# A change to a kernel

A Trainium2 kernel in raw Bass. Each change is traced through the code before it is run; then its result is given, and at the end why.

## The inputs

From the reference program:

~~~python
D_MODEL = 1024
BATCH = 1
SEQ = 512
DEPTH = 1
HEAD_DIM = 64
NA_HEADS = 8
NA_WIDTH = NA_HEADS * HEAD_DIM
NA_ROWS = 8
NA_COLS = 16
GRID_W = 64
DIL_PAIRS = ((128, 1), (512, 4), (2048, 16))
NB_GROUPS = len(DIL_PAIRS)
NB_HEADS_PER_GROUP = 4
NB_HEADS = NB_GROUPS * NB_HEADS_PER_GROUP
NB_WIDTH = NB_HEADS * HEAD_DIM
ALIBI_MAX_EXP = 8.0
LOCAL_QBLOCK = 64
D_FF = 2816
N_IN = 3 * NA_WIDTH + 3 * NB_WIDTH + 2 * D_MODEL
NORM_EPS = 1e-6
ATTN_SCALE = HEAD_DIM ** -0.5
DEPTH_2 = 2
PLE_DIM = 256
ROPE_THETA = 10000.0
EPS = 1e-6
NEG_INF = -1e30
A_HEADS = 8
A_KV_GROUPS = 2
A_CMP_LEN = 32
A_CMP_STRIDE = 16
A_CMP_HIDDEN = 256
A_SEL_LEN = 64
A_TOPK = 16
A_WINDOW = 512
A_Q_CHUNK = 128
A_FORCE_BONUS = 1e4
B_HEADS = 8
B_KV_HEADS = 2
B_WINDOW = 128
B_BLOCK = 128
C_HEADS = 8
C_Q_RANK = 256
C_KV_RANK = 256
C_NOPE = 64
C_ROPE = 32
C_V = 64
C_Q_BLOCK = 128
D_FF_2 = int(math.ceil(8 * D_MODEL / 3 / 256)) * 256
A_Q = A_HEADS * HEAD_DIM
A_KV = A_KV_GROUPS * HEAD_DIM
def setup_inputs(seed=0):
    out = dict(first_inputs(seed))
    for name, value in second_inputs(seed + 1).items():
        if name != "x":
            out[name + "_2"] = value
    return out
def setup_inputs(seed=0):
    import zlib
    import numpy as np
    out = dict(_drawn_inputs(seed))
    spreads = {}
    factors = {'ffn2_post_g': 3.46,
     'mix_norm_2': 4.234,
     'a_cmp_pos_k_2': 8.0,
     'b_sinks_2': 8.0,
     'c_q_norm_2': 8.0,
     'c_kv_norm_2': 8.0,
     'ple_norm_2': 7.033}
    for name, (base, spread) in spreads.items():
        noise = np.random.default_rng([zlib.crc32(name.encode()), seed]).standard_normal(out[name].shape)
        drawn = base * np.exp(spread * noise) if base else spread * noise
        out[name] = jnp.asarray(drawn.astype(out[name].dtype))
    for name, factor in factors.items():
        out[name] = (out[name] * factor).astype(out[name].dtype)
    return out
~~~

## The kernel

This version passes the check below. Parts that the changes do not touch are left out, as marked.

~~~python
from contextlib import ExitStack
import numpy as np
import concourse.bass as bass
from concourse import mybir
F32 = mybir.dt.float32
F32R = mybir.dt.float32r
I32 = mybir.dt.int32
ALU = mybir.AluOpType
ACT = mybir.ActivationFunctionType
AX = mybir.AxisListType.X
T = 512
DM = 1024
KC = 8
FF = 2816
FC = 22
EPS = 1e-6
NEG = -1e30
BIG = 3e38
BASE = 16512
K = 1024
# ... lines 21 to 35 left out
NRAW, NSPL, NMISC, NSWAP = 3, 4, 12, 4
# ... lines 37 to 39 left out
    def then_inc(self, *a):
        return self
    def wait_ge(self, *a):
        return self
    def matmul(self, *a, **k):
        return self
# ... lines 46 to 53 left out
    def tensor_tensor(self, *a, **k):
        return self
    def tensor_scalar(self, *a, **k):
        return self
# ... lines 58 to 76 left out
    def wait_ge(self, *events):
        for ev in events:
            if ev is None or (self.dry and not isinstance(ev, list)):
                continue
            if isinstance(ev, list):
                self.wait_ge(*ev)
                continue
            for sem, v in self.at[ev]:
                if v > self.met.get(sem, 0):
                    self.met[sem] = v
                    self.eng.wait_ge(self.sems[sem], v)
    def then_inc(self, ins, sem, *events):
        self.count[sem] += 1
        for ev in events:
            self.at[ev] = [(sem, self.count[sem])]
        return ins.then_inc(self.sems[sem], 1)
# ... lines 93 to 95 left out
    def __init__(self, bufs, oldest=False):
        self.bufs = bufs
        self.given = [0] * len(bufs) if oldest else None
        self.gives = 0
        self.free = [[] for _ in bufs]
        self.n = 0
        self.out = set()
    def take(self):
        while self.n % len(self.bufs) in self.out:
            assert len(self.out) < len(self.bufs)
            self.n += 1
        if self.given:
            self.n = min((k for k in range(len(self.bufs)) if k not in self.out), key=lambda k: self.given[k])
        i = self.n % len(self.bufs)
        self.n += 1
        self.out.add(i)
        return i, self.bufs[i], self.free[i]
    def give(self, i, *events):
        self.free[i] = list(events)
        self.gives += 1
        if self.given:
            self.given[i] = self.gives
        self.out.remove(i)
class Plan:
# ... lines 120 to 135 left out
        self.split_to = -1
# ... lines 137 to 140 left out
    def step(self, kind, **k):
        k["kind"], k["n"] = kind, len(self.steps)
        self.steps.append(k)
        return k["n"]
# ... lines 145 to 149 left out
    def landing(self, sem):
        self.landed[sem] = self.landed.get(sem, 0) + 16
        ev = ("land", sem, self.landed[sem])
        self.at[ev] = [(sem, self.landed[sem])]
        return ev
# ... lines 155 to 157 left out
        before = ("land", sem, self.landed[sem]) if sem in self.landed else None
# ... lines 159 to 173 left out
        self.xT = t([128, KC, T], 0)
# ... lines 175 to 180 left out
        self.gn = t([128, len(GAINS), KC], o)
        self.gcn = t([128, 8], o + 416)
        self.gh = t([128, 2, KC], o + 448)
        self.ones = t([128, 128], o + 512)
        self.acc = t([128, T], o + 1024)
        self.rstd = t([128, T], o + 3 * K)
        self.st = t([128, 256], o + 5 * K)
        self.tmp = Ring([t([128, T], o + (6 + 2 * i + 2 * (i > 5)) * K) for i in range(7)])
        assert o + 22 * K + BASE <= 229368
        self.Sr = Ring([t([128, T], RA + (78 + 2 * i) * K) for i in range(5)] + [t([128, T], o + 18 * K)])
        banks = [self.nc.alloc_psum_tensor(f"bk{i}", [128, T], F32) for i in range(8)]
        self.PB = Ring(banks[0:4])
        self.OB = Ring(banks[4:8], oldest=True)
        self.half = self.st[:, 240:248]
        self.vt = self.st[:, 232:240]
        self.nv = self.st[:, 248:256]
        self.acc_free = None
        self.acc_tok = None
        self.last_square = None
        self.v_free = None
        self.v_tok = None
        self.rf_tok = None
        self.nv_tok = None
        self.oT_free = None
    def unit(self, name, m, c0, n, ahead=2):
        u = len(self.units)
        self.units.append((name, m, c0, n))
        self.split_to = max(self.split_to, u + ahead)
        return u, self.spl[u % NSPL][:, 0, 0:n], self.spl[u % NSPL][:, 1, 0:n]
    def stream(self, ahead, on=("act", "dve")):
        u = len(self.units) - 1
        self.step("stream", load_to=u + ahead + 2, split_to=u + ahead, on=on)
    def dense(self, parts, xs, M=128, ring=None):
        b, bank, bt = (ring or self.PB).take()
# ... lines 215 to 221 left out
    def abreast(self, names, xs, cut=1):
# ... lines 223 to 249 left out
    def square_in(self, src, first, *t, on="pool"):
        if first:
            n = self.step("square", src=src, q=None, f=self.acc_free, t=list(t))
            return (n, "a"), (n, "a")
        i, q, f = self.tmp.take()
        n = self.step("square", src=src, q=q, f=f, t=list(t), acc_t=self.acc_tok, on=on)
        if on == "sums":
            self.last_square = (i, q, (n, "a"))
            return self.acc_tok, (n, "a")
        self.tmp.give(i, (n, "p"))
        return (n, "p"), (n, "a")
    def rms(self, width, tok, dst, free, n=4, squares=(), summed=None):
        got, held = [], []
        summed = [] if summed is None else summed
        def first():
            b, bank, bt = self.PB.take()
            late, self.last_square = (None if squares else self.last_square), None
            s = self.step("var", bank=bank, bt=bt, tok=tok, cols=n, width=width, v_free=self.v_free,
                          accs=squares or [[self.acc]], late=late and late[1:])
            if late:
                self.tmp.give(late[0], (s, "pe"))
            summed.append((s, "pe"))
            if not squares:
                self.acc_free = (s, "pe")
            held.append((b, bank, (s, "d")))
            self.sums_bank = held[-1]
            self.v_tok = (s, "p")
        def second(nv=0, dst=dst, at=0):
            b, bank, bt = held.pop() if held else self.PB.take()
            s = self.step("rstd", bank=bank, bt=bt, dst=dst, free=free, v=self.v_tok, nv=nv, at=at, behind=None)
            self.v_free = [(s, "pe"), (s, "nv")] if nv else (s, "pe")
            self.PB.give(b, (s, "a"))
            got.append((s, "a"))
            return s, bank
        return first, second, got
# ... lines 285 to 290 left out
        first, second, got = self.rms(DM, self.acc_tok, self.rstd[:], self.vec_now(), n=n)
# ... lines 292 to 319 left out
    def embed(self, l, m0, ps_at, w_at, free, raw_at=None):
        ps = self.tile([128, 2, 2, T], ps_at, F32R)
        ws = self.tile([128, 2, 2, 2, 256], w_at, F32R)
        raw, ready, sums = [], [], {}
# ... lines 324 to 346 left out
            n = self.step("dense", bank=bank[:], bt=bt, parts=[(None, tiles)], load_to=-1, split_to=-1)
# ... lines 348 to 357 left out
    def postnorm(self, gain, ft, xt, gi, product, store, n=4):
        first, second, got = self.rms(DM, self.acc_tok, self.rstd[:], self.vec_now())
        self.stream(4, on=("act",))
# ... lines 361 to 363 left out
        self.stream(4, on=("dve",))
# ... lines 365 to 393 left out
        free = self.now()
# ... lines 395 to 540 left out
    def gates(self, name, ms, H, sooner=()):
# ... lines 542 to 560 left out
            n = self.step("dense", bank=bank[:], bt=bt, parts=[(u, tiles[2 * k:2 * k + 2])], load_to=u + 4, split_to=u + 2,
                          first=k == 0, last=k == 3)
# ... lines 563 to 590 left out
        for half in (0, 1):
# ... lines 592 to 612 left out
    def project(self, name, m, xs, dst, free, view=lambda a: a, M=128):
        return self.evacuate(self.PB, *self.dense([(name, m, 0, list(range(8)))], xs, M), dst, free, view=view, M=M)
    def evacuate(self, ring, b, bank, tok, dst, free, view=lambda a: a, M=128):
# ... lines 616 to 625 left out
    def tokens_first(self, name, ncol, per, xs, dst, free, toks_of=None, nk=8, by=None):
# ... lines 627 to 629 left out
        for k0 in range(0, nk, per):
            u, wh, wl = self.unit(name, 0, k0 * ncol, per * ncol)
            ws = []
            for j in range(per):
                xh, xl, xt = xs(k0 + j)
# ... lines 635 to 643 left out
    def go(self):
        D, tile, RA = self.D, self.tile, self.RA
        tmp, PB, OB, st = self.tmp, self.PB, self.OB, self.st
# ... lines 647 to 650 left out
        xt = [self.landing(f"x{c}") for c in range(KC)]
# ... lines 652 to 654 left out
        self.one_tok, self.half_tok, self.gh_tok = ("one", "half", "gh")
        b, bank, _ = OB.take()
# ... lines 657 to 659 left out
        for c in range(KC):
            ht.append(self.gained(0, c, xt[c]))
            if c in START:
# ... lines 663 to 669 stand in the diff
        post, ft = self.add_post(free)
        fetch, halves, product, store = self.embed(0, 0, 40 * K, 32 * K, free)
        self.down("f1_d", FC, xs, post, early=True, at=((2, fetch), (4, halves)))
        xt, ht = self.postnorm(lambda c: self.gh[:, 0, c:c + 1], ft, xt, 2, product, store)
        H = self.hs(ht)
        fr = self.now()
# ... lines 676 to 708 left out
        for h in range(8):
            for qt in range(4):
# ... lines 711 to 715 left out
                def done(t, es, h=h, qt=qt):
# ... lines 717 to 722 left out
                na_us.append(dict(
                    half=h % 2, most=2, w=256, q=lambda h=h, qt=qt, p0=p0: qa[p0:p0 + 64, h // 2, qt * 128:(qt + 1) * 128],
# ... lines 725 to 727 left out
                    scale=0.125, nm=nm(qt * 8 + h), sm=sm(qt * 8 + h), open=opn, done=done,
# ... lines 729 to 736 left out
        fr = self.now()
# ... lines 738 to 748 left out
        for g in range(3):
# ... lines 750 to 769 left out
            for t, hh in order:
# ... lines 771 to 793 left out
                us.append(dict(
                    half=hh % 2, most=4, w=(b - a) * 128,
# ... lines 796 to 800 left out
                    vt=lambda v_t=v_t: v_t, o=lambda t=t, hh=hh, obk=obk: head_out(obk[t][1], hh),
                    sms=dil_cols(S_SM, t, hh), rss=dil_cols(S_RS, t, hh), ot=lambda t=t, obk=obk: obk[t][2]))
            back = [lambda: there.extend(self.gate_back("ga", m) for m in range(2))]
# ... lines 804 to 808 left out
        def sums(n=n):
# ... lines 810 to 812 left out
        fr = self.now()
# ... lines 814 to 831 left out
        free = self.now()
# ... lines 833 to 835 left out
        xt, ht = self.postnorm(lambda c: self.gn[:, 3, c:c + 1], ft, xt, 4, product, store)
        xs = self.ffn("f2", ht, wide=2)
        free = self.now()
        post, ft = self.add_post(free)
        fetch, halves, product, store = self.embed(1, 0, 40 * K, 32 * K, free)
        self.down("f2_d", FC, xs, post, early=True, at=((2, fetch), (4, halves)))
# ... lines 842 to 866 stand in the diff
        rp = self.st[:, 0:63]
        z = (self.step("zero", dst=rp, t=self.now()), "d")
        z = self.load(rp[:, 16:47], D["rpb"], z)
# ... lines 870 to 872 left out
    def rope_tables(self):
# ... lines 874 to 884 left out
        done = []
# ... lines 886 to 903 left out
    def merge(self, mg, fr, branches, group, hooks=None, view=None, there=()):
        toks = [None] * KC
        back = Ring([self.tile([128, T], self.RA + (80 + 2 * i) * K) for i in range(4)])
        back.free = [[fr] for _ in range(4)]
        order = [(m0, n, m) for m0 in range(0, KC, group) for n in range(len(branches)) for m in range(m0, m0 + group)]
        got = []
        def fetch(j):
            if j < len(order):
                _, n, m = order[j]
# ... lines 913 to 944 left out
    def rope(self, bank, b, tok, parts, cs, sn, tr, free, normed=False, then=None, later=False, done=None, rows=(0, 128)):
# ... lines 946 to 955 left out
        before = ("land", sem, self.landed[sem]) if sem in self.landed else None
        r0, r1 = rows
        pairs = [(slice(r0, r1, 2), slice(r0 + 1, r1, 2)), (slice(r0 + 1, r1, 2), slice(r0, r1, 2))]
        for _ in pairs:
# ... lines 960 to 976 left out
    def layer(self, L, xt, ht):
        D, tile, RA = self.D, self.tile, self.RA
        tmp, PB, OB, st = self.tmp, self.PB, self.OB, self.st
        nm, sm, columns, cn = self.nm, self.sm, self.columns, self.cn
        H = self.hs(ht)
        fr = self.now()
        s_ = str(L)
# ... lines 984 to 1026 left out
        def roped(name, m, dst, fr=fr, then=None):
            b, bank, tok = self.dense([(name, m, 0, list(range(8)))], H)
            res = []
            def fn():
                if not rr_t:
                    turned_tables()
                parts = dst if then is not None else [(dst, 0, 128)]
# ... lines 1034 to 1067 left out
        def heads_in(m, later=False, between=None):
            width = 256 if m % 2 else 384
            u, wh, wl = self.unit("cup" + s_, m, 0, 2 * width)
            res = []
            for n, x in ((1, 1), (0, 0), (0, 2))[:width // 128]:
                b, bank, bt = PB.take()
                tiles = []
                for c in range(2):
# ... lines 1076 to 1082 stand in the diff
            def turning():
                places = to_place[m // 2] = []
                def rotated(d):
                    for f in places:
                        f(d)
                    places[:] = [d]
                b, bank, tok = res[2]
                self.rope(bank, b, tok, [(pe[m // 2], 0, 128)], rt_[:, 2, :], rt_[:, 3, :], r_t[2:4], [fr, idle], later=later,
                          done=rotated)
            got = []
            for R, (b, bank, tok) in ((kf, res[0]), (qf, res[1])):
                took = [R[j].take() for j in range(2)]
                w = []
                if later and R is qf:
                    k = self.step("rows", dst=[took[j][1][64 * j:64 * j + 64, :] for j in range(2)],
                                  src=[bank[64 * j:64 * j + 64, :] for j in range(2)],
                                  t=[tok, took[0][2], took[1][2], fr, idle])
                    w = [(k, "d")] * 2
                for j in range(2 - len(w)):
                    k = self.step("copied", dst=took[j][1][64 * j:64 * j + 64, :], src=bank[64 * j:64 * j + 64, :],
                                  t=[tok, took[j][2], fr, idle])
# ... lines 1104 to 1109 stand in the diff
            qt2 = []
            def place(d):
                rows = ((32, 64), (0, 96))[m % 2]
                k = self.step("rows", dst=[tq[1 - j][1][32 + 32 * j:64 + 32 * j, :] for j in range(2)],
                              src=[pe[m // 2][rows[j]:rows[j] + 32, :] for j in range(2)],
# ... lines 1115 to 1132 left out
        for h, qt in [(hp + 4 * j, qt) for hp in range(4) for qt in (0, 2, 1, 3) for j in range(2)]:
# ... lines 1134 to 1143 left out
            def done(t, es, h=h, qt=qt):
# ... lines 1145 to 1160 left out
        fr = self.now()
# ... lines 1162 to 1173 left out
        for qt in range(4):
            for h in range(8):
# ... lines 1176 to 1180 left out
                def done(tok, es, qt=qt, h=h):
# ... lines 1182 to 1190 left out
                us.append(dict(
                    half=h // 4, most=4 if qt == 0 else 2, w=(qt + 1 - a) * 128,
# ... lines 1193 to 1198 left out
                    vt=lambda: v_t, o=lambda qt=qt, h=h: half_out(obk[qt][1], h), extra=extra,
                    sms=columns(S_SM, qt * 8 + h, 1), rss=columns(S_RS, qt * 8 + h, 1), ot=lambda qt=qt: obk[qt][2]))
        k2 = [tile([128, 2, 2, 560], RA + int(o_ * K), F32R) for o_ in (32, 52)]
        w2 = tile([128, 2, 192], RA + 41 * K)
# ... lines 1203 to 1205 left out
        def keys(kv, fr):
# ... lines 1207 to 1214 left out
                kt2[kv].extend(w_)
                return w_[0] + w_[1]
            if kv == 0:
# ... lines 1218 to 1223 stand in the diff
                tmp.give(i, *put(r_, d))
            for g in range(2):
                for p0, sh in ((0, 0), (64, 1)):
# ... lines 1227 to 1231 left out
        fr = self.now()
# ... lines 1233 to 1238 left out
        def squeeze(kv, half):
# ... lines 1240 to 1242 left out
            for j4 in (2 * half, 2 * half + 1):
                u, wh, wl = self.unit("cw1" + s_, kv, j4 * 1024, 1024)
                ws = []
                for jj in range(4):
                    j = j4 * 4 + jj
                    xh, xl = (k2[kv][:, p, :, :].rearrange("p g t -> p (g t)")[:, 2 * j:2 * j + 1089:16] for p in range(2))
# ... lines 1249 to 1256 left out
            def flip():
                i2, yy, f2 = tmp.take()
                b2, bank2, bt2 = OB.take()
                k = self.step("gelu", t=(c, "a"), bank=bank2, bt=bt2,
                              hb=st[:, 160 + 2 * kv:162 + 2 * kv], x=xx, y=yy, f2=f2,
                              h=hids[kv][:].rearrange("p c g n -> p c (g n)")[:, :, 0:69], free=fr)
                OB.give(b2, (k, "b", 1))
                tmp.give(i, (k, "d"))
                tmp.give(i2, (k, "d"))
                hid_t.append((k, "d"))
# ... lines 1267 to 1284 left out
        b, bank, bt = OB.take()
# ... lines 1286 to 1291 left out
        def crossing(hs, last):
            return self.step("cmp_cross", banks=[g[1] for g in got], bts=[g[2] for g in got], qq=qq, qt_=list(qt_), kcm=kcm,
                             kc_t=kc_t, dst=cross, hs=hs, last=last)
        crossing((2, 3, 0), False)
# ... lines 1296 to 1305 stand in the diff
        sg = tile([128, 4, 24], RA + 45 * K)
        sgs = tile([128, 4, 24], RA + 55 * K)
        n = self.step("gates", sg=sg, sgs=sgs, src=va[:, :, 384:408], t=[fr2, v_t])
# ... lines 1309 to 1314 left out
        for qt in range(4):
            for kind in range(2):
                for h in range(8):
# ... lines 1318 to 1352 left out
                    def later(qt=qt, kind=kind, h=h, f_=cmp_scores):
# ... lines 1354 to 1357 left out
                    def done(tok, es, qt=qt, kind=kind, h=h):
# ... lines 1359 to 1382 left out
        fr = self.now()
# ... lines 1384 to 1400 left out
        post, xt, ht = residual(7 + 3 * L, xt)
# ... lines 1402 to 1404 left out
        post, xt, ht = residual(8 + 3 * L, xt)
        self.down("f3" + s_ + "_d", FC, xs, post)
        self.factor()
        H = self.hs(ht)
        fr = self.now()
        if L == 0:
            fetch, halves, product, store = self.embed(1, 4, RA, RA + 8 * K, fr, raw_at=RA + 16 * K)
        new, back, due, ht = [], {}, [], []
        if L == 1:
            self.goal, self.goal_t = tile([128, KC, T], RA), []
        def squares():
            for f in due:
                f()
            due.clear()
# ... lines 1419 to 1422 left out
        def gate(m, bg, gb, tg):
            i, s, f = tmp.take()
            io, o, to = back[m]
            k = self.step("gated", g=gb, tg=tg, o=o, to=to, s=s, f=f, r=self.rf_tok, sum=None)
            PB.give(bg, (k, "g"))
            tmp.give(io, (k, "o"))
            n = self.step("ple", m=m, s=s, t=[(k, "o"), xt[m]])
# ... lines 1430 to 1436 stand in the diff
                                  scale=self.gn[:, 12, m:m + 1])
                    self.goal_t.append((k, "a"))
# ... lines 1439 to 1446 stand in the diff
            if L == 0 and m == 5:
                halves()
            squares()
            if L == 0 and m == KC - 1:
                for j in range(4):
                    product(j)
                ht = [self.gained(9, c, list(new[c]), tg) for c in range(3)]
            if self.factor_due:
                self.late.append(lambda a=(m, bg, gb, tg): gate(*a))
# ... lines 1456 to 1464 stand in the diff
            xt = [[a, b] for a, b in zip(xt, ht)]
            for j in range(4):
                store(j)
            self.factor()
        return xt, ht
# ... lines 1470 to 1487 left out
    src = bank[0:4, 0:256].rearrange("p (k c) -> p k c", k=2)
# ... lines 1489 to 1491 left out
def tensor(e, P):
    pe = e.eng
    def three(o, wh, wl, xh, xl, start, stop):
        pe.matmul(o, wh, xh, start=start, stop=False)
        pe.matmul(o, wh, xl, start=False, stop=False)
        return pe.matmul(o, wl, xh, start=False, stop=stop)
    for s in P.steps:
        kind, n = s["kind"], s["n"]
        if kind == "here":
            e.here((n, "pe"))
        elif kind == "idle_products":
            e.wait_ge(P.one_tok)
            for _ in range(12):
                pe.matmul(s["bank"], P.ones[:], P.ones[:], start=True, stop=True)
        elif kind == "dense":
            e.wait_ge(s["bt"])
            for i, (u, tiles) in enumerate(s["parts"]):
                if u is not None:
                    e.wait_ge(("hi", u), ("lo", u))
                for j, (wh, wl, xh, xl, xt) in enumerate(tiles):
                    e.wait_ge(xt)
                    end = j == len(tiles) - 1
                    last = end and s.get("last", True)
                    ins = three(s["bank"], wh, wl, xh, xl, i == 0 and j == 0 and s.get("first", True),
# ... lines 1516 to 1521 stand in the diff
                u, *planes = s["us"][k][c // per]
                xh, xl, xt = s["xs"][c]
                e.wait_ge(("hi", u), ("lo", u), xt, s["bts"][k])
                wh, wl = (w[:, c % per * 128:(c % per + 1) * 128] for w in planes)
                ins = three(s["banks"][k][:], wh, wl, xh, xl, c == 0, c == KC - 1)
                if c == KC - 1:
                    e.then_inc(ins, "sums", ("used", u), (n, "pe", k))
                elif c % per == per - 1:
                    e.then_inc(ins, "sums", ("used", u))
        elif kind == "tokens":
            u = s["u"]
            e.wait_ge(("hi", u), ("lo", u))
            for i, w in enumerate(s["ws"]):
                e.wait_ge(w["xt"])
                first, last = w["k"] == 0, w["k"] == s["nk"] - 1
                for t in range(4):
                    e.wait_ge(s["bts"][t])
# ... lines 1539 to 1542 left out
                    if t == 3 and i == len(s["ws"]) - 1:
                        e.then_inc(ins, "sums", ("used", u), (n, "pe", t))
                    elif last:
                        e.then_inc(ins, "sums", (n, "pe", t))
        elif kind == "var":
            e.wait_ge(s["bt"], s["tok"], P.one_tok)
# ... lines 1549 to 1560 left out
            e.then_inc(ins, "stats", (n, "pe"))
        elif kind == "flip":
            e.wait_ge(*s["bts"], P.c_tok)
# ... lines 1564 to 1641 left out
        elif kind == "cmp_v":
# ... lines 1643 to 1646 left out
            e.then_inc(ins, "stats", (n, "pe"))
        elif kind == "cmp_cross":
            e.wait_ge(*s["bts"], s["kc_t"])
# ... lines 1650 to 1672 left out
        elif kind == "cmp_value":
            e.wait_ge(s["bt"], s["t"], s["vc_t"])
# ... lines 1675 to 1679 left out
def scalar(e, P):
    act = e.eng
    def halves(s):
        while e.parted <= min(s["split_to"], len(P.units) - 1):
# ... lines 1684 to 1688 left out
            e.then_inc(act.copy(P.spl[u % NSPL][:, 0, 0:n], P.raw[u % NRAW][:, 0:n]), "halves", ("hi", u))
            e.parted += 1
    for s in P.steps:
# ... lines 1692 to 1698 stand in the diff
                halves(s)
        elif kind == "tokens":
            halves(s)
# ... lines 1702 to 1710 left out
        elif kind == "gain":
            e.wait_ge(s["t"], P.g_tok)
            gi, c = s["gi"], s["c"]
            e.then_inc(act.activation(P.hT[:, 0, c, :], P.xT[:, c, :], ACT.Copy, scale=P.gn[:, gi, c:c + 1]), "acts", (n, "a"))
# ... lines 1715 to 1724 left out
        elif kind == "swiglu":
            for w in s["ws"]:
                e.wait_ge((n, "g", w["j"]), w["fe"])
                e.then_inc(act.activation(w["e"][:], w["s"][:], ACT.Tanh, scale=0.5), "acts", (n, "t", w["j"]))
            for w in s["ws"]:
                e.wait_ge((n, "p", w["j"]), s["free"])
                e.then_inc(act.copy(w["hi"], w["s"][:]), "acts", (n, "a", w["j"]))
        elif kind == "split":
            e.wait_ge(s["t"])
            e.then_inc(act.copy(s["hi"], s["src"]), "acts", (n, "a"))
        elif kind == "score":
            for j, b in enumerate(s["bs"]):
                for i, w in enumerate(b["ws"]):
                    S = b["S"][:, w["at"]:w["at"] + w["w"]]
                    e.wait_ge((n, "m", j, i))
                    e.then_inc(act.activation(S, S, ACT.Exp, bias=w["nm"], scale=-1.0, accum_out=w["sm"]), "exps", (n, "e", j, i))
# ... lines 1741 to 1777 left out
        elif kind == "copied":
            e.wait_ge(s["t"])
            e.then_inc(act.activation(s["dst"], s["src"], ACT.Square if s.get("square") else ACT.Copy, scale=s.get("scale", 1.0)),
                       "acts", (n, "a"))
        elif kind == "leave":
            e.wait_ge(s["v"], s["done"], s["f"])
            e.then_inc(act.activation(s["rows"][:, 0, :], s["banks"][0][:], ACT.Copy, scale=P.vt[:, s["t"]:s["t"] + 1]),
                       "acts", (n, 0))
        elif kind == "gelu":
            e.wait_ge((n, "y"))
            y = s["y"][:, 0:140].rearrange("p (c n) -> p c n", c=2)[:, :, 0:69]
            e.then_inc(act.activation(y, y, ACT.Tanh, scale=0.7978845608028654), "acts", (n, "t"))
        elif kind == "cmp_cross":
            if s["last"]:
                e.wait_ge((n, "pe", 0))
                e.then_inc(act.copy(s["dst"][:, 0, :], s["banks"][0][:]), "acts", (n, "a"))
# ... lines 1794 to 1801 left out
        elif kind == "gates":
            e.wait_ge(s["t"])
            e.then_inc(act.activation(s["sg"][:], s["src"], ACT.Tanh, scale=0.5), "acts", (n, "a"))
# ... lines 1805 to 1808 left out
def vector(e, P):
    dve = e.eng
    def rests(s):
        while e.parted <= min(s["split_to"], len(P.units) - 1):
            u = e.parted
            n = P.units[u][3]
            e.wait_ge(("hi", u))
            hi, lo = (P.spl[u % NSPL][:, p, 0:n] for p in range(2))
            e.then_inc(dve.tensor_tensor(lo, P.raw[u % NRAW][:, 0:n], hi.bitcast(F32), ALU.subtract), "rests", ("lo", u))
            e.parted += 1
    def vec(ins, *events):
        return e.then_inc(ins, "vecs", *events)
    for s in P.steps:
        kind, n = s["kind"], s["n"]
        if kind == "here":
            e.here((n, "dve"))
        elif kind == "begin":
            vec(dve.memset(P.ones[:], 1.0), P.one_tok)
            vec(dve.memset(P.half, -0.5), P.half_tok)
# ... lines 1828 to 1834 stand in the diff
                rests(s)
        elif kind == "square":
            if s["q"] is not None and s["on"] == "dve":
                e.wait_ge((n, "a"), s["acc_t"])
                vec(dve.tensor_tensor(P.acc[:], P.acc[:], s["q"][:], ALU.add), (n, "p"))
        elif kind == "gain":
            gi, c = s["gi"], s["c"]
            e.wait_ge((n, "a"), s["t"], s["low"], P.g_tok)
            vec(dve.scalar_tensor_tensor(P.hT[:, 1, c, :], P.xT[:, c, :], P.gn[:, gi, c:c + 1], P.hT[:, 0, c, :].bitcast(F32),
                                         ALU.mult, ALU.subtract), (n, "d"))
        elif kind == "var":
# ... lines 1846 to 1851 stand in the diff
                vec(dve.tensor_copy(P.nv[:, 0:s["nv"]], P.vt[:, 0:s["nv"]]), (n, "nv"))
        elif kind == "by_rstd":
            e.wait_ge(s["r"], s["t"])
            vec(dve.tensor_tensor(s["dst"], s["src"], s.get("rs", P.rstd[0:s["dst"].shape[0], :]), ALU.mult), (n, "d"))
# ... lines 1856 to 1862 left out
        elif kind == "swiglu":
            for w in s["ws"]:
                e.wait_ge(w["tg"], w["f"], s["r"])
# ... lines 1866 to 1877 left out
                vec(dve.tensor_tensor(w["lo"], w["s"][:], w["hi"].bitcast(F32), ALU.subtract), (n, "d", w["j"]))
        elif kind == "split":
            e.wait_ge((n, "a"), s["t"])
            vec(dve.tensor_tensor(s["lo"], s["src"], s["hi"].bitcast(F32), ALU.subtract), (n, "d"))
        elif kind == "score":
            for j, b in enumerate(s["bs"]):
                e.wait_ge((n, "pe", j), b["f"])
                for i, w in enumerate(b["ws"]):
                    c, k = w["at"], w["w"]
                    e.wait_ge(w["tt"])
                    e.then_inc(dve.tensor_tensor_reduce(b["S"][:, c:c + k], b["bank"][:, c:c + k], w["table"], -w["scale"],
# ... lines 1889 to 1920 left out
        elif kind in ("zero", "ones"):
# ... lines 1922 to 1951 left out
        elif kind == "weigh":
            for r in range(4):
                s4, o4 = (a[:, :, r * 128:(r + 1) * 128] for a in (s["s"], s["o"]))
                e.wait_ge((n, "pe", r), s["f"], s["ot"])
                vec(dve.tensor_tensor(s4, s["banks"][r][:, 0:384].rearrange("p (c l) -> p c l", c=3), o4, ALU.mult), (n, "d", r))
# ... lines 1957 to 1963 stand in the diff
            e.wait_ge(s["tg"], s["r"], s["f"])
            vec(dve.tensor_tensor(s["s"][:], s["g"][:], P.rstd[:], ALU.mult), (n, "g"))
        elif kind == "opened":
            x = s["s"]
            e.wait_ge(s["t"], s["to"], s["f"])
# ... lines 1969 to 1975 left out
                vec(dve.tensor_tensor(s["sum"][:], s["sum"][:], x[:], ALU.add), (n, "d"))
        elif kind == "merged":
            e.wait_ge((n, "a"), s["t"])
            vec(dve.scalar_tensor_tensor(s["lo"], s["s"][:], 0.5, s["hi"].bitcast(F32), ALU.mult, ALU.subtract), (n, "d"))
# ... lines 1980 to 2005 left out
            vec(dve.tensor_scalar(s["dst"][:], y[:], -3.1415925, None, ALU.max), (n, "d"))
# ... lines 2007 to 2043 left out
                vec(dve.tensor_scalar(x[:, ch, :], s["bank"][:, ch * 70:ch * 70 + 69], s["hb"][:, ch:ch + 1], None, ALU.add),
                    (n, "b", ch))
# ... lines 2046 to 2058 left out
                vec(dve.tensor_copy(s["dst"][:, 1, :], s["banks"][1][:]), (n, "d"))
# ... lines 2060 to 2076 left out
            vec(dve.scalar_tensor_tensor(S3, s["bank"][:, 0:256].rearrange("p (h n) -> p h n", h=8), 0.125, mk,
                                         ALU.mult, ALU.add), (n, "b"))
# ... lines 2079 to 2096 left out
            e.wait_ge((n, "pe"), s["f"])
            vec(dve.tensor_copy(s["PT"][:, 0:256], s["bank"][:, 0:256]), (n, "d"))
        elif kind == "plus":
            x = P.xT[:, s["m"], :]
# ... lines 2101 to 2107 stand in the diff
            e.wait_ge(s["v"], s["done"], s["f"])
            vec(dve.tensor_scalar(s["rows"][:, 1, :], s["banks"][1][:], P.vt[:, s["t"]:s["t"] + 1], None, ALU.mult), (n, 1))
def gpsimd(e, P):
    pool = e.eng
    for s in P.steps:
        kind, n = s["kind"], s["n"]
# ... lines 2114 to 2117 left out
            pool.dma_start(s["dst"], s["src"]).then_inc(e.sems[s["sem"]], 16)
        elif kind == "square":
            if s["q"] is not None and s["on"] == "pool":
                e.wait_ge((n, "a"), s["acc_t"])
                e.then_inc(pool.tensor_tensor(P.acc[:], P.acc[:], s["q"][:], ALU.add), "pools", (n, "p"))
        elif kind == "var":
# ... lines 2124 to 2129 stand in the diff
        elif kind == "scale_table":
            e.wait_ge(s["t"], s["r"])
            e.then_inc(pool.tensor_tensor(s["x"], s["x"], P.rstd[:], ALU.mult), "pools", (n, "p"))
        elif kind == "rope":
            e.wait_ge(s["t"])
            e.then_inc(pool.tensor_tensor(s["sw"][:], s["sw"][:], s["sn"], ALU.mult), "pools", (n, "s"))
def sync(e, P):
    sp = e.eng
    def weights(to):
        while e.loaded <= min(to, len(P.units) - 1):
            i = e.loaded
            name, m, c0, n = P.units[i]
            if i >= NRAW:
                e.wait_ge(("hi", i - NRAW), ("lo", i - NRAW))
            sp.dma_start(P.raw[i % NRAW][:, 0:n], P.D[name][m, :, c0:c0 + n]).then_inc(e.sems[f"w{i % NRAW}"], 16)
            e.loaded += 1
    for s in P.steps:
        kind, n = s["kind"], s["n"]
        if kind == "begin":
            sp.dma_start(P.gn[:], P.D["gains"]).then_inc(e.sems["g"], 16)
            for c in range(KC):
                sp.dma_start(P.xT[:, c, :], P.D["xT"][:, c, :]).then_inc(e.sems[f"x{c}"], 16)
# ... lines 2152 to 2158 left out
        elif kind == "swap":
            e.wait_ge(s["t"])
            for to, of in s["pairs"]:
                sp.dma_start(s["sw"][to, :], s["y"][of, :]).then_inc(e.sems[s["sem"]], 16)
        elif kind == "leave":
            for h in range(2):
                e.wait_ge((n, h))
                sp.dma_start(P.out[s["t"], :, h * T:(h + 1) * T], s["rows"][:, h, :]).then_inc(e.sems[f"o{2 * s['t'] + h}"], 16)
        elif kind == "end":
            e.wait_ge([("land", sem, v) for sem, v in P.landed.items() if sem[0] in "omh"])
def build(nc, D, out):
# ... lines 2170 to 2176 left out
    P = Plan(nc, D, out)
    for u in range(len(P.units)):
        P.at["raw", u] = [(f"w{u % NRAW}", 16 * (u // NRAW + 1))]
    with ExitStack() as ctx:
        names = [n for group in SIGNALS.values() for n in group] + LANDINGS
        sems = {n: ctx.enter_context(nc.semaphore("s_" + n)) for n in names}
# ... lines 2183 to 2186 left out
        def _(eng):
# ... lines 2188 to 2200 left out
def _fm(w, cols=None):
# ... lines 2202 to 2261 left out
    I = {k: np.asarray(v) for k, v in inputs.items()}
# ... lines 2263 to 2321 left out
    w2 = []
# ... lines 2323 to 2338 left out
~~~

## The check

Each version is built for the chip and then run in the instruction-level simulator with its race detector on. The run must end, and the outputs must be finite and agree with the reference within bounds. A version can fail by a data race, a semaphore race, a deadlock, NaN or inf, wrong values, a read of memory that it has not written, or a refusal by the build. The simulator fills memory that was never written with NaN and refuses most reads of bytes that still belong to an earlier tile.

## Change 1, to the kernel above

~~~diff
--- before.py
+++ after.py
@@ -663,7 +663,7 @@
                 self.step("stream", load_to=-1, split_to=START[c], on=("act", "dve"))
         def sums():
             for c in range(KC):
-                self.acc_tok, r = self.square_in(self.xT[:, c, :], c == 0, xt[c], on="dve")
+                self.acc_tok, r = self.square_in(self.xT[:, c, :], c == 0, xt[c], on="dve" if c < KC - 1 else "sums")
             self.factor()
         xs = self.ffn("f1", ht, hook=self.rope_tables(), wide=1, cut=2, then=sums)
         free = self.now()
@@ -842,25 +842,33 @@
         xt, ht = self.postnorm(lambda c: self.gh[:, 1, c:c + 1], ft, xt, 6, product, store)
         for L in range(2):
             xt, ht = self.layer(L, xt, ht)
-        first, _, _ = self.rms(DM, self.acc_tok, None, None)
+        last = self.last
+        bank = PB.bufs[last["bank"]]
         lower = [OB.take() for t in range(4)]
         upper = [PB.take() for t in range(3)]
-        bts = [g[2] for g in lower + upper]
-        def flip(bts, todo):
-            n = self.step("flip", bts=bts, todo=[(bank[:, (m % 4) * 128:(m % 4) * 128 + 128],
-                                                  self.goal[:, m, t * 128:(t + 1) * 128], self.goal_t[m]) for m, t, bank in todo])
-            return (n, "pe")
-        flip(bts, [(m, t, lower[t][1]) for m in range(4) for t in range(4)]
-             + [(m, t, upper[t][1]) for m in range(4, 7) for t in range(3)])
-        first()
-        _, bank, bt = self.sums_bank
-        done = [flip([], [(7, t, upper[t][1]) for t in range(3)]), flip([bt], [(m, 3, bank) for m in range(4, 8)])]
+        ups = [upper[0][1], upper[1][1], upper[2][1], bank]
+        def summed(h, b, bt):
+            return self.step("sum_half", h=h, bank=b, bt=bt, tok=last["acc"], q=last["q"], t=last["sq"][h], v_free=self.v_free)
+        def flip(h, bts):
+            out = []
+            for t in (2 * h, 2 * h + 1):
+                n = self.step("flip", bts=bts, todo=[((lower[t][1] if m < 4 else ups[t])[:, (m % 4) * 128:(m % 4) * 128 + 128],
+                                                      self.goal[:, m, t * 128:(t + 1) * 128],
+                                                      self.goal_t[m if m < KC - 1 else m + h]) for m in range(KC)])
+                out.append((n, "pe"))
+            return out
+        v0 = summed(0, ups[2], upper[2][2])
+        done = flip(0, [lower[0][2], lower[1][2], upper[0][2], upper[1][2]])
         rows = tile([128, 4, 2, T], RA + 16 * K)
-        banks = [[lower[t][1], upper[t][1] if t < 3 else bank] for t in range(4)]
-        for t in range(4):
-            self.step("leave", t=t, rows=rows[:, t], banks=banks[t], v=self.v_tok, done=done[t // 3], f=self.goal_free)
-            for h in range(2):
-                self.landing(f"o{2 * t + h}")
+        def leave(h, v):
+            for t in (2 * h, 2 * h + 1):
+                self.step("leave", t=t, rows=rows[:, t], banks=[lower[t][1], ups[t]], v=(v, "p"), done=done[t], f=self.goal_free)
+                for j in range(2):
+                    self.landing(f"o{2 * t + j}")
+        v1 = summed(1, bank, last["free"])
+        done += flip(1, [lower[2][2], lower[3][2], (v0, "d"), (v1, "d")])
+        leave(0, v0)
+        leave(1, v1)
         self.step("end")
     def bias_tables(self):
         D = self.D
@@ -1076,7 +1084,7 @@
                     xh, xl, xt_ = CX(n)(c)
                     a_ = width * c + 128 * x
                     tiles.append((wh[:, a_:a_ + 128], wl[:, a_:a_ + 128], xh, xl, xt_))
-                k = self.step("dense", bank=bank[:], bt=bt, parts=[(u, tiles)], load_to=u + 4, split_to=u + 2)
+                k = self.step("dense", bank=bank[:], bt=bt, parts=[(u, tiles)], load_to=u + 4, split_to=u if later else u + 2)
                 res.append((b, bank, (k, "pe")))
                 if between is not None and n == 1:
                     between()
@@ -1104,6 +1112,8 @@
                     w.append((k, "a"))
                 PB.give(b, *w)
                 got.append((took, w))
+            if later:
+                self.stream(2)
             if m % 2 == 0:
                 turning()
             tq = got[1][0]
@@ -1218,6 +1228,7 @@
                 kt2[kv].append(roped("kc" + s_, 0, lambda r: [(r, 0, 128)], fr=fr, then=put))
             else:
                 b, bank, tok = self.dense([("kc" + s_, 1, 0, list(range(8)))], H)
+                self.stream(3)
                 i, r_, f = tmp.take()
                 d = self.times_rstd(r_[:], bank[:], [tok, f])
                 PB.give(b, d)
@@ -1296,10 +1307,10 @@
         n = crossing((1,), True)
         cross_t = [(n, "a"), (n, "d")]
         for g in range(2):
-            b, bank, bt = OB.take()
+            b, bank, bt = PB.take()
             n = self.step("cmp_v", g=g, bank=bank, bt=bt, hr=hr, w2=w2, t=[d, w2_t], bd=bd, bd_t=bd_t)
             vc_t = (n, "a")
-            OB.give(b, vc_t)
+            PB.give(b, vc_t)
         tmp.give(i3, (n, "pe"))
         for g in range(2):
             OB.give(got[g][0], cross_t[g])
@@ -1430,7 +1441,7 @@
             tmp.give(i, (n, "d"))
             new.append([(n, "d")])
             def square():
-                self.acc_tok, r = self.square_in(self.xT[:, m, :], m == 0, (n, "d"), on="pool" if m < KC - 1 else "sums" if L == 1 else "dve")
+                self.acc_tok, r = self.square_in(self.xT[:, m, :], m == 0, (n, "d"), on="pool" if m < KC - 1 else "dve")
                 new[m].append(r)
                 if L == 1:
                     k = self.step("copied", dst=self.goal[:, m, :], src=self.xT[:, m, :], t=[(n, "d"), fr],
@@ -1439,8 +1450,36 @@
             due.append(square)
         bring(0)
         bring(1)
+        def last_by_halves():
+            m = KC - 1
+            b, bank, bt = PB.take()
+            u, wh, wl = self.unit("plg" + s_, m, 0, K)
+            k = self.step("dense_halves", bank=bank, bt=bt, u=u, load_to=u, split_to=u,
+                          tiles=[(wh[:, c * 128:(c + 1) * 128], wl[:, c * 128:(c + 1) * 128], *H(c)) for c in range(KC)])
+            squares()
+            i, s, f = tmp.take()
+            iq, q, fq = tmp.take()
+            io, o, to = back[m]
+            last = dict(bank=b, q=q, acc=self.acc_tok, free=[], sq=[])
+            for h in range(2):
+                cols = slice(256 * h, 256 * h + 256)
+                g = self.step("gated", g=bank[:, cols], tg=(k, "pe", h), o=o[:, cols], to=to, s=s[:, cols], f=f, r=self.rf_tok,
+                              sum=None, cols=cols)
+                n = self.step("ple", m=m, s=s[:, cols], t=[(g, "o"), xt[m]], cols=cols)
+                w = self.step("square", src=self.xT[:, m, cols], q=q[:, cols], f=fq, t=[(n, "d")], acc_t=None, on="sums")
+                w2 = self.step("copied", dst=self.goal[:, m, cols], src=self.xT[:, m, cols], t=[(n, "d"), fr],
+                               scale=self.gn[:, 12, m:m + 1])
+                last["free"].append((g, "g"))
+                last["sq"].append((w, "a"))
+                self.goal_t.append((w2, "a"))
+            PB.give(b, *last["free"])
+            self.last = last
+            self.goal_free = fr
         for m in range(KC):
             bring(m + 2)
+            if L == 1 and m == KC - 1:
+                last_by_halves()
+                return None, None
             bg, gb, tg = self.dense([("plg" + s_, m, 0, list(range(8)))], H)
             if L == 0 and m == 3:
                 fetch()
@@ -1456,9 +1495,6 @@
             else:
                 gate(m, bg, gb, tg)
         xt = new
-        if L == 1:
-            squares()
-            self.goal_free = fr
         if L == 0:
             ht += [self.gained(9, c, list(xt[c]), tg) for c in range(3, KC)]
             squares()
@@ -1516,6 +1552,22 @@
                                 last and i == len(s["parts"]) - 1)
                     if last:
                         e.then_inc(ins, "sums", ("used", u), (n, "pe"))
+        elif kind == "dense_halves":
+            u = s["u"]
+            e.wait_ge(s["bt"], ("hi", u), ("lo", u))
+            for h in range(2):
+                for j, (wh, wl, xh, xl, xt) in enumerate(s["tiles"]):
+                    e.wait_ge(xt)
+                    ins = three(s["bank"][:, 256 * h:256 * h + 256], wh, wl, xh[:, 256 * h:256 * h + 256], xl[:, 256 * h:256 * h + 256],
+                                j == 0, j == KC - 1)
+                e.then_inc(ins, "sums", (n, "pe", h))
+        elif kind == "sum_half":
+            e.wait_ge(s["bt"], s["tok"], s["t"], P.one_tok)
+            for a in (P.acc, s["q"]):
+                for c in (2 * s["h"], 2 * s["h"] + 1):
+                    ins = pe.matmul(s["bank"][:, c:c + 1], a[:, c * 128:(c + 1) * 128], P.ones[:, 0:1],
+                                    start=a is P.acc and c == 2 * s["h"], stop=a is not P.acc, skip_group_check=True)
+            e.then_inc(ins, "stats", (n, "pe"))
         elif kind == "abreast":
             for c, k in s["order"]:
                 per = KC // len(s["us"][k])
@@ -1692,7 +1744,7 @@
         kind, n = s["kind"], s["n"]
         if kind == "here":
             e.here((n, "act"))
-        elif kind in ("dense", "abreast", "squeeze"):
+        elif kind in ("dense", "dense_halves", "abreast", "squeeze"):
             halves(s)
         elif kind == "stream":
             if "act" in s["on"]:
@@ -1828,7 +1880,7 @@
             e.wait_ge(P.g_tok)
             for i, j in ((0, 1), (1, 5)):
                 vec(dve.tensor_scalar(P.gh[:, i, :], P.gn[:, j, :], 0.5, None, ALU.mult), P.gh_tok)
-        elif kind in ("dense", "abreast", "squeeze", "tokens"):
+        elif kind in ("dense", "dense_halves", "abreast", "squeeze", "tokens"):
             rests(s)
         elif kind == "stream":
             if "dve" in s["on"]:
@@ -1846,6 +1898,10 @@
             k = s["cols"] * len(s["accs"])
             e.wait_ge((n, "pe"), s["v_free"])
             vec(dve.tensor_scalar(P.vt[:, 0:k], s["bank"][:, 0:k], 1.0 / s["width"], EPS, ALU.mult, ALU.add), (n, "d"))
+        elif kind == "sum_half":
+            c = 2 * s["h"]
+            e.wait_ge((n, "pe"), s["v_free"])
+            vec(dve.tensor_scalar(P.vt[:, c:c + 2], s["bank"][:, c:c + 2], 1.0 / DM, EPS, ALU.mult, ALU.add), (n, "d"))
         elif kind == "rstd":
             if s["nv"]:
                 e.wait_ge(s["v"])
@@ -1957,7 +2013,7 @@
         elif kind == "gated":
             x = s["s"]
             e.wait_ge(s["tg"], s["r"], s["f"])
-            vec(dve.tensor_tensor(x[:], s["g"][:], P.rstd[:], ALU.mult), (n, "g"))
+            vec(dve.tensor_tensor(x[:], s["g"][:], P.rstd[:, s.get("cols", slice(0, T))], ALU.mult), (n, "g"))
             e.wait_ge((n, "t"), s["to"])
             vec(dve.scalar_tensor_tensor(x[:], x[:], 1.0, s["o"][:], ALU.add, ALU.mult), (n, "o"))
         elif kind == "sigmoid":
@@ -2101,7 +2157,7 @@
             e.wait_ge(s["t"])
             vec(dve.tensor_tensor(x, x, s["bank"][:], ALU.add), (n, "d"))
         elif kind == "ple":
-            x = P.xT[:, s["m"], :]
+            x = P.xT[:, s["m"], s.get("cols", slice(0, T))]
             e.wait_ge(s["t"])
             vec(dve.scalar_tensor_tensor(x, s["s"][:], 0.5, x, ALU.mult, ALU.add), (n, "d"))
         elif kind == "leave":
@@ -2124,6 +2180,10 @@
             k = s["cols"] * len(s["accs"])
             e.wait_ge((n, "d"), P.half_tok)
             e.then_inc(pool.tensor_tensor(P.vt[:, 0:k], P.vt[:, 0:k], P.half[:, 0:k], ALU.pow), "pools", (n, "p"))
+        elif kind == "sum_half":
+            c = 2 * s["h"]
+            e.wait_ge((n, "d"), P.half_tok)
+            e.then_inc(pool.tensor_tensor(P.vt[:, c:c + 2], P.vt[:, c:c + 2], P.half[:, 0:2], ALU.pow), "pools", (n, "p"))
         elif kind == "both":
             e.wait_ge(s["t"])
             e.then_inc(pool.tensor_tensor(s["dst"], s["dst"], s["src"], ALU.add), "pools", (n, "p"))
~~~

### Trace

1. The diff, hunk by hunk.
- 663: the last first-FFN square goes `on="sums"`; touches `tmp`, `last_square`, `acc_tok`.
- 842: tail rewritten; four `OB` banks, three `PB` takes, `last["bank"]`, `sum_half`, four `flip`, `leave`, `vt[:, 0:4]`, `goal_t[0..8]`.
- 1076, 1104: `split_to=u` when `later`, then `stream(2)`; `raw`/`spl` rings.
- 1218: `stream(3)` after the `kc` dense.
- 1296: `cmp_v` banks come from `PB`, not `OB`.
- 1430: square of m=7 always "dve".
- 1439: `last_by_halves`; one `PB` bank, two `tmp` tiles, `back[7]`, columns 0:256 and 256:512.
- 1456: removes `squares()` and `goal_free = fr` for L=1.
- 1516: TensorE `dense_halves`, `sum_half`.
- 1692, 1828: `halves`/`rests` run for `dense_halves`.
- 1846, 2124: VectorE and GpSimd `sum_half`.
- 1957, 2101: `cols` in `gated`, `ple`.

2. Hunk 663. For c=7, `square_in` returns the old `acc_tok` and stores `last_square = (i, q, (n, "a"))`. `first()` passes it as `late=late and late[1:]` and gives the tile back at `(s, "pe")`. Neither `on == "dve"` nor `on == "pool"` matches, so no add touches `acc`. The TensorE `var` body that consumes `late` is left out.

3. Split pacing. Does every unit get split before TensorE waits on `("hi", u), ("lo", u)`? `halves` and `rests` loop while `parted <= split_to`, and `split_to=u` includes u. `stream(2)` then gives `load_to=u+4, split_to=u+2`, the old values. `stream(3)` loads to u+5, whose `weights` wait is `("hi", u+2), ("lo", u+2)`, inside split u+3. Unit u+3 uses `spl[(u+3)%4]`, the slot of u-1, whose dense step comes earlier in the plan. The wait on `used` inside `halves` is left out. No cycle forms from these counts.

4. Loading the last unit. The printed `sync` branches do not name `dense_halves`; its dispatch lines are left out. With dense steps at `load_to=u + 4` as in the printed ones, the m=6 step runs after `bring(8)`, and unit m=7 lies within four of it. No later unit reuses its slot, so the missing `("used", u)` event has no waiter.

5. `cmp_v` on `PB`. `take` returns `self.free[i]` as `bt`, and `PB.give(b, vc_t)` hands the bank on after the ScalarE read. How many `PB` banks are out there is left out. A full ring would trip the `assert` in `take` at build time.

6. `dense_halves` for L=1, m=7. Call the bank B, shape [128, 512] fp32, one 2 KiB bank. After `bt`, `hi` and `lo`:
- h=0: 8 tiles × 3 = 24 matmuls into `B[:, 0:256]`, then `then_inc(ins, "sums", (n, "pe", 0))`, count c0.
- h=1: 24 matmuls into `B[:, 256:512]`, then count c0+1.
The waits in h=1 are `e.wait_ge(xt)`, already met in h=0, so `met` emits nothing. TensorE starts h=1 directly behind h=0. The `start=True` of h=1 clears written bits and leaves data, and group 0 is complete, so the sums themselves hold.

7. Who reads B, and when? `gated` for h=0 has `g=bank[:, cols]`, `tg=(k, "pe", h)`. VectorE runs `e.wait_ge(s["tg"], s["r"], s["f"])`, then `tensor_tensor(x[:], s["g"][:], P.rstd[:, cols], ALU.mult)`. That wait is sums ≥ c0, `rf_tok` and the free list of the `tmp` tile. `rf_tok` comes from an earlier `factor()`. The free list `f` holds events of steps planned before this take. None of these is count c0+1.

The other direction: TensorE waits on `(g, "g")` only through `last["free"]` in `summed(1, ...)`, which follows `dense_halves`. So the VectorE read of `B[:, 0:256]` and the 24 TensorE writes to `B[:, 256:512]` are unordered. All 128 partitions are used, so all four quadrants are shared.

The Trainium skill, page "PSUM — Partial Sum Buffer", states that a TensorE write and a VectorE read on one bank and quadrant collide even at disjoint columns. Its rule is to guard by bank and quadrant and never by address. This pair breaks that rule in raw Bass, with nothing to serialise it. VectorE may still be busy with `gate(6)` work, which changes timing but adds no ordering edge.

8. Half 1 of `gated` waits `(k, "pe", 1)`, so TensorE has finished with B. `s[:, cols]`, `q[:, cols]`, `xT[:, 7, cols]` and `goal[:, 7, cols]` are disjoint between halves, in SBUF. `ple` waits `(g, "o")` and `xt[7]`. The square and the `copied` step wait `(n, "d")`.

9. `goal_t` indices. `squares()` in `last_by_halves` stands in for the loop's own call, which the early return skips. With squares 0..6 appended, the halves land at 7 and 8, matching `m + h`. If `gate(6)` were deferred through `self.late`, no `dense` would follow to flush that list; where `factor_due` is cleared is left out. `goal_free = fr` is set again.

10. Tail takes. B was given back, and the ring index stands one past it, so three `PB` takes return the other three banks, provided none is out. `ups[3]` is B.

11. `sum_half` h=0 on `ups[2]`. It waits `upper[2][2]`, the `acc` token, `sq[0]` and `one_tok`.
- acc, c=0: `start=True`, column 0.
- acc, c=1: bit clear, overwrites column 1.
- q, c=0 and 1: accumulate.
For h=1 the columns are 2 and 3 of B, after both `(g, "g")`. It reads `q[:, 256:512]` after `sq[1]`. Operands are SBUF fp32 [128,128] and [128,1], output PSUM. The `skip_group_check` argument cannot be checked against a printed signature, since the `var` body is left out.

VectorE reads the bank after `(n, "pe")` and `v_free`. GpSimd touches only `vt` and `half` in SBUF, after `(n, "d")`. The columns 0:2 and 2:4 of `vt` are disjoint.

12. Flips. t=0,1 write `lower[0..1]` and `ups[0..1]` after their free lists. Meanwhile VectorE reads `ups[2]`, a different bank. t=2,3 wait `(v0, "d")` and `(v1, "d")` before overwriting `ups[2]` and B. Columns (m%4)·128 cover 0:512 of each bank. `leave` t waits `(v, "p")` and `done[t]`. ScalarE reads `lower[t]` and VectorE reads `ups[t]`, while TensorE works on banks t=2,3. `rows` at RA+16K is guarded by `goal_free`. Landings o0..o7 come once each.

13. Weighing. The tail, the pacing and the sums close on printed waits. Open points rest on unseen lines: the `late` path, free `PB` banks and the weight load. The printed fault is step 7: a VectorE read of bank B unordered against TensorE writes into the same bank, present on every schedule. The addresses are disjoint, so a detector going by bytes alone would let it through. The check counts PSUM bank conflicts as races, and the forecast is that this one is reported.

Verdict before the run: it fails with a data race (chance of passing: 30 in 100).

### Result

The version failed with a data race.

~~~text
PsumBankConflict: PSUM bank conflict (core 0): DVE READ(bk3) and the earlier PE WRITE(bk3) both use PSUM bank 3, partitions 0-31, and nothing orders them: the earlier instruction is PE instruction #14036 and engine DVE is only synchronized with PE instructions through #14016.
Prior Instruction I-29922 :  PE Matmult out=[dt.float32@bk3_set+256:[[512, 128], [1, 256]]] in=[dt.float32r@t2_50_set+7424:[[8192, 128], [1, 256]], dt.float32r@t10_58_set+768:[[2048, 128], [1, 128]]] start_tensor_calc=False stop_tensor_calc=False tile_size=(128, 128) tile_position=(0, 0) 
Current Instruction I-13301 : DVE TensorTensor wait:S[s_pools]>=108 out=[dt.float32@t19_67_set:[[512, 128], [1, 256]]] in=[dt.float32@bk3_set:[[512, 128], [1, 256]], dt.float32@t17_65_set:[[512, 128], [1, 256]]] op=AluOpType.mult  update:S[s_vecs]++1
~~~

## Trying a fix

Step 7 found it: bk3 is bank B. PE #14036 is the 20th matmul of half 1, writing columns 256:512, while the VectorE multiply of `gated` half 0 reads columns 0:256. Its `(k, "pe", 0)` wait covers PE only through #14016, the last matmul of half 0. Each half needs its own bank.

~~~diff
--- before.py
+++ after.py
@@ -1453,7 +1453,7 @@
         def last_by_halves():
             m = KC - 1
-            b, bank, bt = PB.take()
+            took = [PB.take() for _ in range(2)]
             u, wh, wl = self.unit("plg" + s_, m, 0, K)
-            k = self.step("dense_halves", bank=bank, bt=bt, u=u, load_to=u, split_to=u,
+            k = self.step("dense_halves", banks=[g[1] for g in took], bts=[g[2] for g in took], u=u, load_to=u, split_to=u,
                           tiles=[(wh[:, c * 128:(c + 1) * 128], wl[:, c * 128:(c + 1) * 128], *H(c)) for c in range(KC)])
             squares()
@@ -1461,8 +1461,8 @@
             iq, q, fq = tmp.take()
             io, o, to = back[m]
-            last = dict(bank=b, q=q, acc=self.acc_tok, free=[], sq=[])
+            last = dict(bank=took[1][0], q=q, acc=self.acc_tok, free=[], sq=[])
             for h in range(2):
                 cols = slice(256 * h, 256 * h + 256)
-                g = self.step("gated", g=bank[:, cols], tg=(k, "pe", h), o=o[:, cols], to=to, s=s[:, cols], f=f, r=self.rf_tok,
+                g = self.step("gated", g=took[h][1][:, cols], tg=(k, "pe", h), o=o[:, cols], to=to, s=s[:, cols], f=f, r=self.rf_tok,
                               sum=None, cols=cols)
                 n = self.step("ple", m=m, s=s[:, cols], t=[(g, "o"), xt[m]], cols=cols)
@@ -1473,5 +1473,6 @@
                 last["sq"].append((w, "a"))
                 self.goal_t.append((w2, "a"))
-            PB.give(b, *last["free"])
+            for h in range(2):
+                PB.give(took[h][0], last["free"][h])
             self.last = last
             self.goal_free = fr
@@ -1555,9 +1556,11 @@
         elif kind == "dense_halves":
             u = s["u"]
-            e.wait_ge(s["bt"], ("hi", u), ("lo", u))
+            e.wait_ge(("hi", u), ("lo", u))
             for h in range(2):
+                e.wait_ge(s["bts"][h])
                 for j, (wh, wl, xh, xl, xt) in enumerate(s["tiles"]):
                     e.wait_ge(xt)
-                    ins = three(s["bank"][:, 256 * h:256 * h + 256], wh, wl, xh[:, 256 * h:256 * h + 256], xl[:, 256 * h:256 * h + 256],
+                    ins = three(s["banks"][h][:, 256 * h:256 * h + 256], wh, wl, xh[:, 256 * h:256 * h + 256],
+                                xl[:, 256 * h:256 * h + 256],
                                 j == 0, j == KC - 1)
                 e.then_inc(ins, "sums", (n, "pe", h))
~~~

Half 1 now writes another bank than the one `gated` half 0 reads. The step takes two of the four `PB` banks, likely all free by then. The three tail takes then go round to the first of the two, leaving out the second, which `last["bank"]` names; both carry their `(g, "g")` events. The main risk is a second fault in the tail, which the failed run had not reached, though its printed waits close. Chance of passing: 84 in 100.

The patched version passed the check.

The run confirms that separate banks for the two halves remove the reported conflict and that the tail ends with right values; the patched version was not run on a chip. The patch cures the fault and does not make half 1 wait for the read of half 0; the wait that it puts between the halves is for the earlier users of half 1's own bank. Separate banks are not the only order that the rule allows: a wait of `gated` half 0 on `(k, "pe", 1)` would also order the pair, but would give up the overlap of the halves. It gives up one more `PB` bank during the step. That all four were likely free was a guess at left-out lines, and the hunks were not tested one by one.

## Why change 1 failed

The rule that decides the case comes from the Trainium skill, "PSUM — Partial Sum Buffer": two engines collide on one bank and quadrant even at disjoint columns, so the guard goes by bank and quadrant. Before the change `gated` waited on `(n, "pe")`, raised after the bank's last matmul. On a chip (not run), an overlap in time raises the collision error and the reader mostly gets wrong data, by that page.

The trace in hindsight. Step 7 decided it, with the right pair and rule. The count of 8 × 3 = 24 matmuls per half holds. The doubt in step 13, whether the detector goes by bytes alone, is settled: it reports by bank and partitions. The kernel built and ran to this point, so the ring `assert` of step 5 did not trip, and TensorE reached h=1, so the last unit was loaded (step 4). The patched version ran through the tail of steps 11 and 12 and passed. Steps 2, 3, 4, 5 and 9 and the `skip_group_check` remark in step 11 rested on left-out lines; step 10 assumed that no `PB` bank was out.

To carry over. When a matmul group is split into column halves so that a reader can start on the first half, check which PSUM bank and quadrants each half uses. If both share a bank and a quadrant, the read must be ordered against the writes of the second half too: either the reader waits for them, or they wait for the reader.
